# A change to a kernel

A Trainium2 kernel in raw Bass for eight cores. Each change is traced through the code before it is run; then its result is given, and at the end why.

## The inputs

From the reference program:

~~~python
D_MODEL = 2048
BATCH = 4
SEQ = 4096
DEPTH = 1
DEC_BATCH = 2
DEC_SEQ = 8192
D_MIX = D_MODEL
C_CONV = D_MIX // 2
CONV_WIDTH = 31
HEAD_DIM = 128
N_HEADS = (D_MIX - C_CONV) // HEAD_DIM
N_KV_HEADS = 2
GROUP = N_HEADS // N_KV_HEADS
WINDOW = 128
BLOCK = 128
ROPE_THETA = 10000.0
NORM_EPS = 1e-6
LN_EPS = 1e-5
D_ATTN = N_HEADS * HEAD_DIM
D_KV = N_KV_HEADS * HEAD_DIM
SPLITS = (C_CONV, C_CONV, C_CONV, D_ATTN, D_KV, D_KV, D_ATTN)
D_IN_PROJ = 3 * C_CONV + 2 * D_ATTN + 2 * D_KV
def setup_inputs(seed: int = 0) -> dict:
    key = jax.random.key(seed)
    ks = jax.random.split(key, 14)
    f32 = jnp.float32
    return {
        "x_prompt": jax.random.normal(ks[0], (BATCH, SEQ, D_MODEL), f32),
        "x_sample": jax.random.normal(ks[1], (DEC_BATCH, DEC_SEQ, D_MODEL), f32),
        "norm_g": 1.0 + 0.02 * jax.random.normal(ks[2], (DEPTH, D_MODEL), f32),
        "w_in": jax.random.normal(ks[3], (DEPTH, D_MODEL, D_IN_PROJ), f32) * D_MODEL ** -0.5,
        "w_dw": jax.random.normal(ks[4], (DEPTH, CONV_WIDTH, C_CONV), f32) * CONV_WIDTH ** -0.5,
        "b_dw": 0.02 * jax.random.normal(ks[5], (DEPTH, C_CONV), f32),
        "conv_ln_g": 1.0 + 0.02 * jax.random.normal(ks[6], (DEPTH, C_CONV), f32),
        "conv_ln_b": 0.02 * jax.random.normal(ks[7], (DEPTH, C_CONV), f32),
        "w_pw": jax.random.normal(ks[8], (DEPTH, C_CONV, C_CONV), f32) * C_CONV ** -0.5,
        "attn_sink": jax.random.normal(ks[9], (DEPTH, N_HEADS), f32),
        "w_out": jax.random.normal(ks[10], (DEPTH, D_MIX, D_MODEL), f32) * D_MIX ** -0.5,
        "final_norm_g": 1.0 + 0.02 * jax.random.normal(ks[11], (D_MODEL,), f32),
    }
~~~

## The kernel

This version passes the check below. Parts that the changes do not touch are left out, as marked.

~~~python
import math
from contextlib import ExitStack
import numpy as np
import concourse.bass as bass
import concourse.mybir as mybir
from concourse.bass_utils import run_bass_kernel_spmd
F32 = mybir.dt.float32
BF16 = mybir.dt.bfloat16
ALU = mybir.AluOpType
AF = mybir.ActivationFunctionType
NCORES = 8
D = 2048
OWN = 4096
STREAM = OWN + 256
NT = 8
# ... lines 16 to 20 left out
RING_BASE, HT_BASE, CONST_BASE, ZONE = 16512, 98432, 131200, 134400
# ... lines 22 to 42 left out
        return -1, n - 4
    return (n - 6) // 4 + 1, (n - 6) % 4
def ht_ready(j):
# ... lines 46 to 54 stand in the diff
def ln0_chunk(t):
    c, odd = divmod(t - LN0_FIRST, 2)
    return c if 0 <= c < 8 and not odd else None
def wave1_order(j):
    if j < NT - 1:
        return [(kind, i) for i in range(8) for kind in ("cg", "cv")]
    o = []
    for i in range(4):
        o.extend([("cg", i), ("cv", 2 * i), ("cv", 2 * i + 1)])
    return o + [("cg", i) for i in range(4, 8)]
# ... lines 65 to 69 left out
def tensor_order():
# ... lines 71 to 73 left out
    def attention(t, part):
        n = t - LAG
        if part == 0 and 0 <= n < 64:
            o.extend([("sc", n, hh) for hh in range(4)])
        if part == 1:
            if 2 <= n < 66:
# ... lines 80 to 88 stand in the diff
        if s == 0:
            o.extend([("k", j, 0), ("k", j, 1)])
        elif s == 1:
            o.extend([("v", j, 0), ("v", j, 1)])
        else:
            o.extend([("val", j, s - 2), ("glu", j, s - 2)])
            if (j, s) == HALO:
                o.extend([("kh", 0), ("kh", 1), ("vh",)])
            if j == 0:
                o.append(("vgh", s - 2))
        for n in fronts(j, s):
            if n < 10:
                front(n)
# ... lines 102 to 118 stand in the diff
            attention(TAIL_PW[oc], 0)
            attention(TAIL_PW[oc], 1)
# ... lines 121 to 151 stand in the diff
    for j, s in W0_ORDER:
        if s == 0:
            o.extend([("k", j, 0), ("k", j, 1)])
        elif s > 1:
            o.append(("glu", j, s - 2))
# ... lines 157 to 184 left out
def slot_last_fill(L):
    if L == 0:
        return ("k", NT - 1, 1)
    if L == 1:
        return ("v", NT - 1, 1)
    if L < 10:
        return ("glu", NT - 1, L - 2)
    if L < 14:
        return ("cg", NT - 1, 2 * (L - 10) + 1)
    h = (L - 14) // 2
    return ("q", 56 + 2 * h + 1) if L % 2 == 0 else ("ag", 56 + 2 * h + 1)
def build_nc():
# ... lines 197 to 204 left out
    cs_d = nc.dram_tensor("cs", [128, 2, STREAM], F32, kind="ExternalInput").ap()
# ... lines 206 to 214 left out
    bank_of, fill_before, unit_value = bank_plan()
# ... lines 216 to 223 left out
    with ExitStack() as es:
        at = lambda name, off, shape, dt: nc.alloc_sbuf_tensor_at(name, shape, dt, offset=off)
        sem = lambda name: es.enter_context(nc.semaphore(name))
        ps = lambda name, shape, dt: es.enter_context(nc.psum_tensor(name, shape, dt))
        C, Z = CONST_BASE, ZONE
# ... lines 229 to 235 stand in the diff
        ssq = at("ssq", C + 1792, [128, 8], F32)
        ssqc = at("ssqc", C + 1824, [128, 8], F32)
        ssq2 = at("ssq2", C + 1856, [128, 4], F32)
        mhalf = at("mhalf", C + 1888, [128, 1], F32)
        mx = [at(f"mx{i}", C + 1920 + 32 * i, [128, 4], F32) for i in range(2)]
# ... lines 241 to 257 left out
        S = [at(f"S{i}", Z + 75264 + 8704 * i, [128, 8, 32, 17], BF16) for i in range(2)]
        xin4 = xin + [at(f"xinb{i}", Z + 75264 + 8704 * i, [128, D], F32) for i in range(2)]
        Tb = [at(f"Tb{i}", Z + 8192 + 16384 * i, [128, 32, 2, 128], BF16) for i in range(2)]
        Tc = [at(f"Tc{i}", Z + 40960 + 4096 * i, [128, 64, 32], BF16) for i in range(2)]
        hx = [at(f"hx{i}", Z + 49152 + 8704 * i, [128, NT, 32, 17], BF16) for i in range(2)]
# ... lines 263 to 268 stand in the diff
        kwin = [at(f"kwin{i}", Z + 49152 + 8192 * i, [128, 2, 768], BF16) for i in range(2)]
        vwin = [at(f"vwin{i}", Z + 52224 + 8192 * i, [128, 6, 256], BF16) for i in range(2)]
        PT = [at(f"PT{i}", Z + (63488, 91808)[i], [128, 3, 512], BF16) for i in range(2)]
        mixA = [at(f"mixA{i}", Z + 66560 + 4096 * i, [128, 4, 512], BF16) for i in range(2)]
        sc = at("sc", Z + 74752, [128, 4, 385], F32)
        P = [at(f"P{i}", Z + 80928 + 3136 * i, [128, 4, 392], BF16) for i in range(2)]
        maskb = at("maskb", Z + 87200, [128, 3, 384], F32)
        L0 = RING_BASE + 2 * 8192
# ... lines 277 to 291 stand in the diff
        gfin = at("gfin_sb", Z + 49152, [128, D], F32)
        identf = tt[1]
        banks = [ps(f"bank{i}", [128, 512], F32) for i in range(8)]
        const_in, csh_in, gfin_in, mask_in = sem("const_in"), sem("csh_in"), sem("gfin_in"), sem("mask_in")
# ... lines 296 to 306 left out
        s_out = [[sem(f"s_out{i}_{c}") for c in range(8)] for i in range(2)]
# ... lines 308 to 313 left out
        hc_in = [sem(f"hc_in{i}") for i in range(2)]
        hcp_in, hcp7_in, hcp_out = sem("hcp_in"), sem("hcp7_in"), sem("hcp_out")
        mixc_in = [sem(f"mixc_in{i}") for i in range(2)]
# ... lines 317 to 338 stand in the diff
                return ht_done, a[0] * 2 + a[1] + 1
            if kind in ("k", "kh", "q"):
                return rope_cos, rope_n[key] + 1
            if kind in ("v", "vh"):
# ... lines 343 to 353 left out
            if kind == "sc":
                return masked_done, 4 * a[0] + a[1] + 1
            if kind == "pt":
                return pt_done, 2 * a[0] + a[1] + 1
# ... lines 358 to 364 stand in the diff
        def t_user(key):
            kind, a = key[0], key[1:]
            if kind in ("k", "kh"):
                return krope_done, krope_n[key] + 1
            if kind in ("glu", "vgh"):
                return glu_done, glu_n[key] + 1
            if kind == "cg":
                return cgate_done, 8 * a[0] + a[1] + 1
            if kind == "q":
                return qrope_done, a[0] + 1
            if kind == "ag":
# ... lines 376 to 382 stand in the diff
            return xin[n % 2], xin_in[n % 2], 16 * (n // 2)
        def wait_slot_free(e, L):
            if L >= RING:
                e.wait_ge(pe_unit, unit_value[slot_last_fill(L - RING)])
        block = es.enter_context(nc.Block())
        @block.sync
        def _(e):
# ... lines 390 to 581 left out
            for j in range(NT):
# ... lines 583 to 594 left out
                if j == NT - 1:
                    e.wait_ge(hc_out[0], 64)
                    e.wait_ge(hc_out[1], 48)
                    e.wait_ge(pe_unit, unit_value[("cg", NT - 1, 5)])
                    e.dma_start(out=hcp[:, 0:7, :], in_=hc_d[0, :, 0:7, :]).then_inc(hcp_in, 16)
# ... lines 600 to 605 stand in the diff
            e.wait_ge(hc_out[1], 64)
            load_win(1)
# ... lines 608 to 659 left out
        def _(e):
            def load_w(L):
                wait_slot_free(e, L)
                e.dma_start(out=wsb[L % RING][:, :], in_=wsl[L, :, :]).then_inc(w_in_sem[L % RING], 16)
# ... lines 664 to 703 left out
            for j, s in W0_ORDER:
# ... lines 705 to 713 left out
                if j == NT - 1:
                    if s == 1:
# ... lines 716 to 718 left out
                        for i in range(2):
                            e.memset(Tb[i][:, :, :, :].rearrange("p a s t -> p (a s t)").bitcast(F32), 0.0).then_inc(tb_zero, 1)
# ... lines 721 to 724 left out
                        spread(1)
                        load_tc(3)
# ... lines 727 to 743 stand in the diff
            e.wait_ge(tb_done, 32)
            for n in range(32):
                e.wait_ge(fin_ms, n + 1)
                e.tensor_tensor(out=ssq2[:, n % 4:n % 4 + 1], in0=ssq2[:, n % 4:n % 4 + 1], in1=mhalf[:, 0:1], op=ALU.pow).then_inc(fin_pow, 1)
        @block.tensor
        def _(e):
            def claim(key):
                if fill_before[key] is not None:
                    s, v = emptied(fill_before[key])
                    e.wait_ge(s, v)
                return banks[bank_of[key]]
# ... lines 755 to 757 left out
            def transpose_x(n):
                e.wait_ge(xn_done, n + 1)
                for u in range(2):
                    pb = claim(("ht", n, u))[:, :].bitcast(BF16)
                    for i in range(8):
                        ins = e.transpose(out=pb[:, i * 128:(i + 1) * 128], in_=xn[n % 2][:, (8 * u + i) * 128:(8 * u + i + 1) * 128], identity=identb[:, :])
                    ins.then_inc(pe_unit, 1)
            def project(key, wt, col, src, t0, n):
                pb = claim(key)
                w3 = wt[:, :].rearrange("p (k c) -> p k c", k=16)
                for k in range(16):
                    ins = e.matmul(pb[:, 0:n], lhsT=w3[:, k, col:col + 128], rhs=src[:, k, t0:t0 + n], start=(k == 0), stop=(k == 15))
                ins.then_inc(pe_unit, 1)
            def value_blocks(key, wt, src, t0):
                pb = claim(key)
                w3 = wt[:, :].rearrange("p (k c) -> p k c", k=16)
                for i in range(2):
                    for k in range(16):
                        ins = e.matmul(pb[:, 256 * i:256 * i + 256], lhsT=src[:, k, t0 + 128 * i:t0 + 128 * i + 128], rhs=w3[:, k, :], start=(k == 0), stop=(k == 15))
# ... lines 777 to 785 left out
            def conv_group(c, g):
                pb = claim(("cv", c, g))
                for i in range(4):
                    a = 4 * g + i
                    e.matmul(pb[:, 128 * i:128 * i + 128], lhsT=Tb[c % 2][:, a, 0, :], rhs=hx[c % 2][:, :, a, 0:16], start=True, stop=False)
                    ins = e.matmul(pb[:, 128 * i:128 * i + 128], lhsT=Tb[c % 2][:, a, 1, :], rhs=hx[c % 2][:, :, a, 1:17], start=False, stop=True)
                ins.then_inc(pe_unit, 1)
            def scores(n):
# ... lines 794 to 796 left out
                for hh in range(4):
                    pb = claim(("sc", n, hh))
                    e.matmul(pb[:, 0:384], lhsT=qT[j % 2][:, 4 * kvh + hh, qb * 128:qb * 128 + 128],
                             rhs=kwin[j % 2][:, kvh, qb * 128:qb * 128 + 384], start=True, stop=True).then_inc(pe_unit, 1)
            def transpose_p(n):
                for g in range(2):
                    pb = claim(("pt", n, g))[:, :].bitcast(BF16)
                    for i in range(2):
                        hh = 2 * g + i
                        e.wait_ge(pnorm_done, 4 * n + hh + 1)
                        for b in range(3):
                            ins = e.transpose(out=pb[:, 256 * b + 128 * i:256 * b + 128 * i + 128], in_=P[n % 2][:, hh, 128 * b:128 * b + 128], identity=identb[:, :])
                    ins.then_inc(pe_unit, 1)
            def values(n):
                j, qb, kvh = unit(n)
                pb = claim(("pv", n))
                e.wait_ge(pt_done, 2 * n + 2)
                for b in range(3):
                    ins = e.matmul(pb[:, :], lhsT=vwin[j % 2][:, qb + b, kvh * 128:kvh * 128 + 128], rhs=PT[n % 2][:, b, :], start=(b == 0), stop=(b == 2))
                ins.then_inc(pe_unit, 1)
            def attention(t, part):
                n = t - LAG
                if part == 0 and 0 <= n < 64:
                    scores(n)
                if part == 1:
                    if 2 <= n < 66:
# ... lines 823 to 838 stand in the diff
                    e.wait_ge(hc_in[0], 16)
                elif oc == 0:
                    e.wait_ge(ln_done, 8 * j + 8)
                pb = claim(("pw", j, oc))
                w8 = wt[:, :].rearrange("p (k c) -> p k c", k=8)
                for k in range(8):
                    ins = e.matmul(pb[:, :], lhsT=w8[:, k, (oc % 4) * 128:(oc % 4) * 128 + 128], rhs=hc[j % 2][:, k, :], start=(k == 0), stop=(k == 7))
                ins.then_inc(pe_unit, 1)
            def output(j, f):
                blk, cg = divmod(f, 4)
                pb = claim(("out", j, f))
                if f == 0:
                    e.wait_ge(pw_done, 8 * j + 8)
                for kh in range(2):
# ... lines 853 to 855 left out
                    for k in range(8):
                        ins = e.matmul(pb[:, :], lhsT=(mixC, mixM)[kh][j % 2][:, k, blk * 128:blk * 128 + 128], rhs=w8[:, k, :], start=(kh == 0 and k == 0), stop=(kh == 1 and k == 7))
# ... lines 858 to 883 left out
            for j in range(NT):
                e.wait_ge(ht_in[j % 2], 16 * (j // 2 + 1))
                for kind, i in wave1_order(j):
                    if kind == "cg":
                        project(("cg", j, i), weights(10 + i // 2), 128 * (i % 2), hT[j % 2], 0, 512)
                    else:
                        if i == 0:
                            e.wait_ge(hx_in[j % 2], 16 * (j // 2 + 1))
# ... lines 892 to 908 stand in the diff
                if oc in TAIL_PW:
                    attention(TAIL_PW[oc], 0)
                    attention(TAIL_PW[oc], 1)
# ... lines 912 to 919 stand in the diff
                    if f == 14 and j + 1 < NT:
                        for oc in range(8):
                            pointwise(j + 1, oc)
        @block.scalar
        def _(e):
            def rms_square(n):
                xb, landed, v = x_home(n)
                e.wait_ge(landed, v)
                if 2 <= n < 12:
                    e.wait_ge(pe_unit, unit_value[("ht", n - 2, 1)])
                elif n >= 12:
                    e.wait_ge(xn_out[n % 2], 16 * ((n - 12) // 2 + 1))
                if n not in DVE_SQUARES:
                    e.activation(out=xn[n % 2][:, :], in_=xb[:, :], func=AF.Square, accum_out=ssq[:, n % 8:n % 8 + 1]).then_inc(fsq_done, 1)
            def rms_scale(n):
                xb, _, _ = x_home(n)
# ... lines 936 to 946 left out
            def swap_halves(key, n):
                pb, t = banks[bank_of[key]], take_th(key)
# ... lines 949 to 951 left out
            def half_tanh(key, c0, n, done):
                t = take_th(key)
                e.wait_ge(pe_unit, unit_value[key])
                e.activation(out=t[:, 0:n], in_=banks[bank_of[key]][:, c0:c0 + n], func=AF.Tanh, scale=0.5).then_inc(done, 1)
# ... lines 956 to 958 left out
            def exps(n):
                e.wait_ge(nm_done, n + 1)
                if n >= 2:
                    e.wait_ge(pe_unit, unit_value[("pt", n - 2, 1)])
# ... lines 963 to 965 left out
            def normalise(n):
                e.wait_ge(rden_done, n + 1)
                for hh in range(4):
                    e.activation(out=P[n % 2][:, hh, 0:384], in_=P[n % 2][:, hh, 0:384], func=AF.Copy, scale=rden[n % 2][:, hh:hh + 1]).then_inc(pnorm_done, 1)
            def pt_copy(n):
                for g in range(2):
                    e.wait_ge(pe_unit, unit_value[("pt", n, g)])
                    if n >= 2 and g == 0:
# ... lines 974 to 998 stand in the diff
                    t, t1 = take_th(key), tt[tt_n[key] % 2]
                else:
                    t, t1 = th0, tt0
                    if c > 0:
                        e.wait_ge(ln_done, c)
                e.wait_ge(ln_pre, 8 * j + c + 1)
                e.activation(out=t[:, :], in_=t1[:, :], func=AF.Tanh, bias=hl[:, 8 + c:9 + c], scale=hl[:, c:c + 1]).then_inc(ln_tanh, 1)
                e.wait_ge(ln_tanh, 8 * j + c + 1)
                e.activation(out=t1[:, :], in_=t1[:, :], func=AF.Identity, bias=cv[:, LN_B + c:LN_B + c + 1], scale=cv[:, LN_G + c:LN_G + c + 1]).then_inc(ln_aff, 1)
            def final_square(j, f):
                blk, cg = divmod(f, 4)
# ... lines 1010 to 1034 left out
            for j, s in W0_ORDER:
# ... lines 1036 to 1043 left out
                else:
# ... lines 1045 to 1049 left out
                    if j == 0:
                        half_tanh(("vgh", s - 2), 32, 32, glu_tanh)
                for n in scaled_fronts(j, s):
                    rms_square(n)
# ... lines 1054 to 1080 stand in the diff
                        w2_step(TAIL_OUT[f])
        @block.vector
        def _(e):
# ... lines 1084 to 1096 left out
            def norm_gain(n):
# ... lines 1098 to 1101 left out
                dst = hTe if j < 0 else hT[j % 2]
# ... lines 1103 to 1141 left out
            def glu_halo(c):
                key = ("vgh", c)
                t, pb = th[th_n[key] % 2], banks[bank_of[key]]
# ... lines 1145 to 1147 left out
            def polyphase(j, c):
                last = glu_n[("vgh", c) if j == 0 else ("glu", j, c)]
# ... lines 1150 to 1157 left out
            def conv_gate(j, oc):
                if j > 0:
                    e.wait_ge(cg_out[oc // 4], 16 * j)
                key = ("cg", j, oc)
                e.wait_ge(cg_tanh, 8 * j + oc + 1)
                e.scalar_tensor_tensor(out=cgs[:, oc, :], in0=th[th_n[key] % 2][:, :], scalar=1.0, in1=banks[bank_of[key]][:, :],
                                       op0=ALU.add, op1=ALU.mult).then_inc(cgate_done, 1)
# ... lines 1165 to 1170 stand in the diff
                                       op0=ALU.mult, op1=ALU.add).then_inc(cve_done, 1)
            def conv_back(c):
                e.wait_ge(cve_done, 8 * c + 8)
                if c >= 2:
                    e.wait_ge(hc_out[c % 2], 16 * (c // 2))
                elif c == 1:
                    e.wait_ge(pe_unit, unit_value[slot_last_fill(9)])
# ... lines 1178 to 1183 stand in the diff
                    e.wait_ge(cs2_in[j % 2], 16 * (j // 2 + 1))
                    if j >= 2:
                        e.wait_ge(pe_unit, unit_value[("sc", 8 * (j - 2) + 7, 3)])
                rope(("q", t), 512, cs2[j % 2], qT[j % 2][:, s, :], qrope_done)
            def ag_gate(t):
# ... lines 1189 to 1193 left out
                e.scalar_tensor_tensor(out=ag[j % 2][:, s, :], in0=th[th_n[key] % 2][:, :], scalar=1.0, in1=banks[bank_of[key]][:, :],
                                       op0=ALU.add, op1=ALU.mult).then_inc(aggate_done, 1)
# ... lines 1196 to 1227 left out
            def w2_step(t):
# ... lines 1229 to 1240 left out
                    inverse_sum(n - 1)
                if 0 <= n < 64:
# ... lines 1243 to 1268 stand in the diff
                    t1 = tt0
                    if c > 0:
                        e.wait_ge(ln_done, n)
                e.tensor_tensor(out=t1[:, :], in0=h[:, c, :], in1=lnr[:, :], op=ALU.mult).then_inc(ln_mul, 1)
                e.wait_ge(ln_mul, n + 1)
                e.tensor_tensor(out=t1[:, :], in0=t1[:, :], in1=lnm[:, :], op=ALU.add).then_inc(ln_pre, 1)
            def ln_second(j, c):
# ... lines 1276 to 1278 left out
                e.scalar_tensor_tensor(out=ln_home(j)[0][:, c, :], in0=t2[:, :], scalar=1.0, in1=t1[:, :],
                                       op0=ALU.add, op1=ALU.mult).then_inc(ln_done, 1)
# ... lines 1281 to 1287 left out
            def residual(j, f):
                blk, cg = divmod(f, 4)
# ... lines 1290 to 1295 left out
                e.tensor_tensor(out=rc, in0=rc, in1=banks[bank_of[("out", j, f)]][:, :], op=ALU.add).then_inc(res_done, 1)
            def final(n):
                e.wait_ge(fin_sq, 4 * n + 4)
# ... lines 1299 to 1301 left out
                e.tensor_reduce(out=s, in_=ssqc[:, 4 * (n % 2):4 * (n % 2) + 4], op=ALU.add, axis=mybir.AxisListType.X).then_inc(fin_sum, 1)
                e.wait_ge(fin_sum, n + 1)
                e.tensor_scalar(out=s, in0=s, scalar1=1.0 / D, scalar2=1e-6, op0=ALU.mult, op1=ALU.add).then_inc(fin_ms, 1)
                e.wait_ge(fin_pow, n + 1)
                rb = r[rbuf(n)]
                for c0, c1 in ((0, 2048),) if n < 31 else ((0, 1024), (1024, 2048)):
                    e.scalar_tensor_tensor(out=rb[:, c0:c1], in0=rb[:, c0:c1], scalar=s, in1=gfin[:, c0:c1], op0=ALU.mult, op1=ALU.mult).then_inc(fin_done, 1)
# ... lines 1309 to 1315 stand in the diff
            for n in (0, 2):
                mean_square(n)
# ... lines 1318 to 1346 left out
            for j in range(NT):
                for kind, i in wave1_order(j):
                    if kind == "cg":
# ... lines 1350 to 1364 stand in the diff
                    w2_step(TAIL_PW[oc])
            for j in range(NT):
# ... lines 1367 to 1376 stand in the diff
                                ln_second(j + 1, f - 5)
                        if f == 11:
# ... lines 1379 to 1388 left out
def _slot(m):
    K, C = m.shape
    nk = K // 128
    return np.ascontiguousarray(m.reshape(nk, 128, C).transpose(1, 0, 2)).reshape(128, nk * C)
def _build_slots(w_in, w_pw, w_out):
    sl = np.empty((NSLOT, 128, 4096), np.float32)
    V, GL, CG, Q, K, VV, AG = 0, 1024, 2048, 3072, 4096, 4352, 4608
# ... lines 1396 to 1472 left out
~~~

## The check

Each version is built for the chip and then run in the instruction-level simulator with its race detector on. The run must end, and the outputs must be finite and agree with the reference within bounds. A version can fail by a data race, a semaphore race, a deadlock, NaN or inf, wrong values, a read of memory that it has not written, or a refusal by the build. The simulator fills memory that was never written with NaN and refuses most reads of bytes that still belong to an earlier tile. The race detector takes semaphore waits and drains, with what follows from them, as order. Queue order serves between TensorE's matmuls and transposes, except in the row-tile case below; on another engine it does not order a compute instruction's write after an earlier compute instruction's read, whatever the distance. It also counts as data races, when nothing orders them, two engines on one PSUM bank and 32-partition quadrant, reads included; two matmuls from different row tiles of one tiling mode into one bank and quadrant; and two Pool instructions in which different Q7 cores both read or both write the same 16 partitions, the cores being counted from each operand's start partition. A wait on an engine's compute instruction covers its earlier compute instructions. Most reads of SBUF or PSUM bytes last written under another tensor's name are refused, padding included.

## Change 1, to the kernel above

~~~diff
--- before.py
+++ after.py
@@ -46,9 +46,7 @@
     return (8, 20)[j] if j < 2 else 20 + 16 * (j - 1)
 LAG = 5
 AHEAD = 4
-STAT_STEP = 3
-def stat_pairs(t):
-    return {STAT_STEP: ((0, 1), (2, 3)), STAT_STEP + 1: ((4, 5), (6, 7))}.get(t, ((), ()))
+JOIN_STEP, SPLIT_STEP, SPREAD_STEP = 1, 2, 4
 LN0_FIRST = 6
 TAIL_PW = {1: 68, 3: 69, 5: 70, 7: 71}
 TAIL_OUT = {0: 72}
@@ -80,9 +78,8 @@
                 o.extend([("pt", n - 2, 0), ("pt", n - 2, 1)])
             if 3 <= n < 67:
                 o.append(("pv", n - 3))
-    def stats(j, cs):
-        if 0 in cs:
-            o.extend([("s1", j), ("s2", j)])
+    def stats(j):
+        o.extend([("s1", j), ("s2", j)])
     for n in range(4):
         front(n)
     for j, s in W0_ORDER:
@@ -102,17 +99,14 @@
     for j in range(NT):
         o.extend([(kind, j, i) for kind, i in wave1_order(j)])
     for t in range(64 + AHEAD):
-        a, b = stat_pairs(t)
         if t < 64:
             o.append(("q", t))
-        stats(0, a)
+        if t == SPREAD_STEP:
+            stats(0)
         attention(t, 0)
         if t >= AHEAD:
             o.append(("ag", t - AHEAD))
-        stats(0, b)
         attention(t, 1)
-        if t == STAT_STEP + 1:
-            o.append(("release", 0))
     for oc in range(8):
         o.append(("pw", 0, oc))
         if oc in TAIL_PW:
@@ -121,31 +115,19 @@
     for j in range(NT):
         for f in range(16):
             o.append(("out", j, f))
-            if f < 4 and j + 1 < NT:
-                stats(j + 1, (2 * f, 2 * f + 1))
+            if f == 1 and j + 1 < NT:
+                stats(j + 1)
             if j == 0 and f in TAIL_OUT:
                 attention(TAIL_OUT[f], 0)
                 attention(TAIL_OUT[f], 1)
-            if f == 4 and j + 1 < NT:
-                o.append(("release", j + 1))
             if f == 14 and j + 1 < NT:
                 o.extend([("pw", j + 1, oc) for oc in range(8)])
     return o
 def bank_plan():
-    bank, before, value, last, done, b, held = {}, {}, {}, {}, 0, 7, set()
-    for key in tensor_order():
-        if key[0] == "release":
-            held.clear()
-            continue
-        b = (b + 1) % 8
-        while b in held:
-            b = (b + 1) % 8
-        bank[key], before[key], last[b] = b, last.get(b), key
-        if key[0] in ("s1", "s2"):
-            held.add(b)
-        else:
-            done += 1
-            value[key] = done
+    bank, before, value, last = {}, {}, {}, {}
+    for n, key in enumerate(tensor_order()):
+        bank[key], before[key], value[key] = n % 8, last.get(n % 8), n + 1
+        last[n % 8] = key
     return bank, before, value
 def th_order():
     o = []
@@ -229,7 +211,7 @@
         wsb = [at(f"ws{i}", RING_BASE + 8192 * i, [128, 4096], BF16) for i in range(RING)]
         hT = [at(f"hT{i}", HT_BASE + 16384 * i, [128, 16, 512], BF16) for i in range(2)]
         identb = at("identb", C, [128, 128], BF16)
-        onesln = at("onesln", C + 256, [128, 128], BF16)
+        onesb = at("onesb", C + 256, [128, 128], BF16)
         cv = at("cv", C + 512, [128, NV], F32)
         hl = at("hl", C + 1696, [128, 16], F32)
         sinks = at("sinks", C + 1760, [128, 8], F32)
@@ -263,6 +245,13 @@
         ys = at("ys", Z + 66560, [128, 32, 128], BF16)
         hcs = [at("hcs0", Z + 75264, [128, 4096], BF16), at("hcs1", RING_BASE + 9 * 8192, [128, 4096], BF16)]
         cgs = at("cgs", Z + 83456, [128, 8, 512], BF16)
+        sqs = at("sqs", RING_BASE + 8 * 8192, [128, 32, 128], BF16)
+        acc = at("acc", Z + 91648, [128, 2, 128], F32)
+        part = at("part", Z + 92672, [128, 2, 128], F32)
+        rot = at("rot", Z + 75264, [128, 3, 256], F32)
+        rn = at("rn", Z + 78336, [128, 2, 128], F32)
+        terms = at("terms", C + 672, [128, 2, 128], BF16)
+        delta = at("delta", C + 1184, [128, 32], BF16)
         qT = [at(f"qT{i}", Z + 8192 + 16384 * i, [128, 8, 512], BF16) for i in range(2)]
         ag = [at(f"ag{i}", Z + 16384 + 16384 * i, [128, 8, 512], BF16) for i in range(2)]
         cs2 = [at(f"csb{i}", Z + 40960 + 4096 * i, [128, 2, 512], F32) for i in range(2)]
@@ -277,15 +266,13 @@
         hcp = at("hcp", L0, [128, 8, 512], BF16)
         lnm0 = at("lnm0", L0 + 8192, [128, 512], F32)
         lnr0 = at("lnr0", L0 + 10240, [128, 512], F32)
-        lnv0 = at("lnv0", L0 + 12288, [128, 512], F32)
-        sq0 = [at(f"sqa{i}", L0 + 14336 + 1024 * i, [128, 512], BF16) for i in range(2)]
+        sp0 = [at(f"spa{i}", L0 + 14336 + 1024 * i, [128, 512], BF16) for i in range(2)]
         tt0 = at("ttl", L0 + 12288, [128, 512], F32)
         th0 = at("thl", L0 + 14336, [128, 512], F32)
         hc = [at("hc0", HT_BASE, [128, 8, 512], BF16), at("hc1", Z + 40960, [128, 8, 512], BF16)]
         lnm1 = at("lnm1", HT_BASE + 24576, [128, 512], F32)
         lnr1 = at("lnr1", HT_BASE + 26624, [128, 512], F32)
-        lnv1 = at("lnv1", HT_BASE + 28672, [128, 512], F32)
-        sq1 = [at(f"sqb{i}", HT_BASE + 30720 + 1024 * i, [128, 512], BF16) for i in range(2)]
+        sp1 = [at(f"spb{i}", HT_BASE + 30720 + 1024 * i, [128, 512], BF16) for i in range(2)]
         mixC = [at("mixC0", HT_BASE + 8192, [128, 8, 512], BF16), at("mixC1", Z + 24576, [128, 8, 512], BF16)]
         mixM = [at("mixM0", HT_BASE + 16384, [128, 8, 512], BF16), at("mixM1", Z + 32768, [128, 8, 512], BF16)]
         r = [at(f"r{i}", Z + (8192, 16384, 74752)[i], [128, D], F32) for i in range(3)]
@@ -317,22 +304,24 @@
         mixm_in = [sem(f"mixm_in{i}") for i in range(2)]
         r_in = [sem(f"r_in{i}") for i in range(3)]
         y_out = [sem(f"y_out{i}") for i in range(3)]
-        pe_unit, stat_done = sem("pe_unit"), sem("stat_done")
+        rot_in = sem("rot_in")
+        pe_unit = sem("pe_unit")
         dsq_done, xtr_done = sem("dsq_done"), sem("xtr_done")
         const_done, ms_done, ht_done, glu_done, tr_done = sem("const_done"), sem("ms_done"), sem("ht_done"), sem("glu_done"), sem("tr_done")
         rope_cos, rope_sin, krope_done, qrope_done = sem("rope_cos"), sem("rope_sin"), sem("krope_done"), sem("qrope_done")
         cgate_done, cve_done, trb_done = sem("cgate_done"), sem("cve_done"), sem("trb_done")
         aggate_done, sink_set, masked_done, max_done, nm_done = sem("aggate_done"), sem("sink_set"), sem("masked_done"), sem("max_done"), sem("nm_done")
         rden_done, pnorm_done, ogate_done = sem("rden_done"), sem("pnorm_done"), sem("ogate_done")
-        stat_a, lnstat_done, lnv_done, lnm_done = sem("stat_a"), sem("lnstat_done"), sem("lnv_done"), sem("lnm_done")
+        red_done, acc_done = [sem(f"red_done{i}") for i in range(2)], [sem(f"acc_done{i}") for i in range(2)]
+        delta_set, join_done, var_done, split_done, spread_set = sem("delta_set"), sem("join_done"), sem("var_done"), sem("split_done"), sem("spread_set")
         ln_mul, ln_pre, ln_aff, ln_done = sem("ln_mul"), sem("ln_pre"), sem("ln_aff"), sem("ln_done")
         pw_done, res_done, fin_sum, fin_ms, fin_done = sem("pw_done"), sem("res_done"), sem("fin_sum"), sem("fin_ms"), sem("fin_done")
         fsq_done, xn_done, glu_tanh, swap_done, v_done = sem("fsq_done"), sem("xn_done"), sem("glu_tanh"), sem("swap_done"), sem("v_done")
         cg_tanh, ag_tanh, exp_done, pt_done = sem("cg_tanh"), sem("ag_tanh"), sem("exp_done"), sem("pt_done")
-        hc_sq_done, lnv_ln, lnr_done, ln_tanh, fin_sq = sem("hc_sq_done"), sem("lnv_ln"), sem("lnr_done"), sem("ln_tanh"), sem("fin_sq")
+        ysq_done, spread_out, ln_tanh, fin_sq = sem("ysq_done"), sem("spread_out"), sem("ln_tanh"), sem("fin_sq")
         pms_done = sem("pms_done")
         mhalf_set, pow_done, fin_pow, tail_done = sem("mhalf_set"), sem("pow_done"), sem("fin_pow"), sem("tail_done")
-        tb_zero, tb_done = sem("tb_zero"), sem("tb_done")
+        tb_zero, tb_done, rstd_done = sem("tb_zero"), sem("tb_done"), sem("rstd_done")
         def emptied(key):
             kind, a = key[0], key[1:]
             if kind == "ht":
@@ -358,7 +347,7 @@
             if kind == "pv":
                 return ogate_done, a[0] + 1
             if kind in ("s1", "s2"):
-                return lnstat_done, a[0] + 1
+                return spread_out, 2 * a[0] + (1 if kind == "s1" else 2)
             if kind == "pw":
                 return pw_done, 8 * a[0] + a[1] + 1
             return res_done, 16 * a[0] + a[1] + 1
@@ -376,7 +365,7 @@
                 return aggate_done, a[0] + 1
             return ln_done, 8 * a[0] + a[1] + 1
         def ln_home(j):
-            return (hcp, lnm0, lnr0, lnv0, sq0) if j == 0 else (hc[j % 2], lnm1, lnr1, lnv1, sq1)
+            return (hcp, lnm0, lnr0, sp0) if j == 0 else (hc[j % 2], lnm1, lnr1, sp1)
         def x_home(n):
             if n < 4:
                 return xin4[n], xin_in[n], 16
@@ -600,6 +589,11 @@
                     e.wait_ge(trb_done, 4 * j + 1)
                     e.dma_start(out=hcp[:, 7, :], in_=hcs[j % 2][:, 0:512]).then_inc(hcp7_in, 16)
                     store_hc(j)
+                    for i in range(2):
+                        e.wait_ge(acc_done[i], 32)
+                    for k in range(1, 4):
+                        e.dma_start(out=rot[0:128 - 32 * k, k - 1, :], in_=acc[32 * k:128, :, :].rearrange("p s v -> p (s v)")).then_inc(rot_in, 16)
+                        e.dma_start(out=rot[128 - 32 * k:128, k - 1, :], in_=acc[0:32 * k, :, :].rearrange("p s v -> p (s v)")).then_inc(rot_in, 16)
                 e.wait_ge(cgate_done, 8 * j + 8)
                 e.dma_start(out=cg_d[j, :, 4:8, :], in_=cgs[:, 4:8, :]).then_inc(cg_out[1], 16)
                 load_hx(j + 2)
@@ -727,17 +721,21 @@
                     if s < 4:
                         load_w(RING + s)
             for j in range(NT):
-                if j < 5:
+                if j < 4:
                     e.wait_ge(pe_unit, unit_value[("cg", j, 0)])
                     load_w(14 + j)
                 if j == NT - 1:
+                    e.wait_ge(acc_done[1], 32)
+                    load_w(18)
+                    load_w(20)
                     e.wait_ge(hc_out[1], 64)
                     e.wait_ge(hcp7_in, 16)
                     load_w(19)
-                    load_w(20)
                     load_w(21)
                 spread(j + 2)
                 load_tc(j + 4)
+            e.wait_ge(var_done, 3)
+            e.tensor_tensor(out=rn[:, 0, :], in0=part[:, 0, :], in1=mhalf[:, 0:1].to_broadcast([128, 128]), op=ALU.pow).then_inc(rstd_done, 1)
             e.wait_ge(hcp_out, 16)
             for L in range(22, NSLOT):
                 load_w(L)
@@ -823,16 +821,12 @@
                         transpose_p(n - 2)
                     if 3 <= n < 67:
                         values(n - 3)
-            def statistics(j, chunks):
-                h, _, _, _, sq = ln_home(j)
-                for c in chunks:
-                    if c == 0:
-                        claim(("s1", j))
-                        claim(("s2", j))
-                    e.wait_ge(hc_sq_done, 8 * j + c + 1)
-                    e.matmul(banks[bank_of[("s1", j)]][:, :], lhsT=onesln[:, :], rhs=h[:, c, :], start=(c == 0), stop=(c == 7))
-                    ins = e.matmul(banks[bank_of[("s2", j)]][:, :], lhsT=onesln[:, :], rhs=sq[c % 2][:, :], start=(c == 0), stop=(c == 7))
-                    ins.then_inc(stat_done, 1)
+            def statistics(j):
+                sp = ln_home(j)[3]
+                for i, key in enumerate((("s1", j), ("s2", j))):
+                    pb = claim(key)
+                    e.wait_ge(spread_set, 2 * j + i + 1)
+                    e.matmul(pb[:, :], lhsT=onesb[0:96, :], rhs=sp[i][0:96, :], start=True, stop=True).then_inc(pe_unit, 1)
             def pointwise(j, oc):
                 wt = weights(22 + oc // 4)
                 if oc == 0 and j == 0:
@@ -892,17 +886,16 @@
                             e.wait_ge(tb_done, 4 * j + 4)
                         conv_group(j, i)
             for t in range(64 + AHEAD):
-                a, b = stat_pairs(t)
                 if t < 64:
                     j, s = divmod(t, 8)
                     e.wait_ge(ht_in[j % 2], 64 + 16 * (j // 2 + 1))
                     project(("q", t), weights(14 + 2 * (s // 2)), 128 * (s % 2), hT[j % 2], 0, 512)
-                statistics(0, a)
+                if t == SPREAD_STEP:
+                    statistics(0)
                 attention(t, 0)
                 if t >= AHEAD:
                     j, s = divmod(t - AHEAD, 8)
                     project(("ag", t - AHEAD), weights(15 + 2 * (s // 2)), 128 * (s % 2), hT[j % 2], 0, 512)
-                statistics(0, b)
                 attention(t, 1)
             for oc in range(8):
                 pointwise(0, oc)
@@ -912,8 +905,8 @@
             for j in range(NT):
                 for f in range(16):
                     output(j, f)
-                    if f < 4 and j + 1 < NT:
-                        statistics(j + 1, (2 * f, 2 * f + 1))
+                    if f == 1 and j + 1 < NT:
+                        statistics(j + 1)
                     if j == 0 and f in TAIL_OUT:
                         attention(TAIL_OUT[f], 0)
                         attention(TAIL_OUT[f], 1)
@@ -974,25 +967,21 @@
                         e.wait_ge(pe_unit, unit_value[("pv", n - 2)])
                     e.activation(out=PT[n % 2][:, :, 256 * g:256 * g + 256],
                                  in_=banks[bank_of[("pt", n, g)]][:, :].bitcast(BF16)[:, 0:768].rearrange("p (b x) -> p b x", b=3), func=AF.Copy).then_inc(pt_done, 1)
-            def squares(j, chunks):
-                h, _, _, _, sq = ln_home(j)
-                for c in chunks:
-                    n = 8 * j + c
-                    if c == 0 and j == 0:
-                        e.wait_ge(hcp_in, 16)
-                    elif c == 7 and j == 0:
-                        e.wait_ge(hcp7_in, 16)
-                    elif c == 0:
-                        e.wait_ge(hc_in[j % 2], 16 * (j // 2 + 1))
-                    if n >= 2:
-                        e.wait_ge(stat_done, n - 1)
-                    e.activation(out=sq[c % 2][:, :], in_=h[:, c, :], func=AF.Square).then_inc(hc_sq_done, 1)
-            def inverse_deviation(j):
-                _, _, lnr, lnv, _ = ln_home(j)
-                e.wait_ge(lnv_done, j + 1)
-                e.activation(out=lnv[:, :], in_=lnv[:, :], func=AF.Ln).then_inc(lnv_ln, 1)
-                e.wait_ge(lnv_ln, j + 1)
-                e.activation(out=lnr[:, :], in_=lnv[:, :], func=AF.Exp, scale=-0.5).then_inc(lnr_done, 1)
+            def conv_squares(c, i):
+                n = 4 * c + i
+                if n == 0:
+                    e.wait_ge(pe_unit, unit_value[slot_last_fill(8)])
+                if n >= 4:
+                    e.wait_ge(acc_done[1], n - 3)
+                e.wait_ge(cve_done, 8 * c + 2 * i + 2)
+                e.activation(out=sqs[:, 8 * i:8 * i + 8, :], in_=ys[:, 8 * i:8 * i + 8, :], func=AF.Square).then_inc(ysq_done, 1)
+            def spread_copy(j):
+                _, lnm, lnr, _ = ln_home(j)
+                if j > 1:
+                    e.wait_ge(ln_pre, 8 * j)
+                for key, dst in ((("s1", j), lnr), (("s2", j), lnm)):
+                    e.wait_ge(pe_unit, unit_value[key])
+                    e.activation(out=dst[:, :], in_=banks[bank_of[key]][:, :], func=AF.Copy).then_inc(spread_out, 1)
             def ln_silu(j, c):
                 key = ("ln", j, c)
                 if j > 0:
@@ -1054,27 +1043,30 @@
                 for n in scaled_fronts(j, s):
                     rms_scale(n)
             for j in range(NT):
-                for oc in range(8):
-                    half_tanh(("cg", j, oc), 0, 512, cg_tanh)
+                due = None
+                for kind, i in wave1_order(j):
+                    if kind == "cg":
+                        half_tanh(("cg", j, i), 0, 512, cg_tanh)
+                    if due is not None:
+                        conv_squares(j, due)
+                        due = None
+                    if kind == "cv" and i % 2 == 1:
+                        due = i // 2
+                if due is not None:
+                    conv_squares(j, due)
             for t in range(64 + AHEAD):
-                squares(0, stat_pairs(t)[0])
                 w2_step(t)
-                squares(0, stat_pairs(t)[1])
-                if t == STAT_STEP + 1:
-                    inverse_deviation(0)
+                if t == SPREAD_STEP:
+                    spread_copy(0)
             for oc in range(8):
                 if oc in TAIL_PW:
                     w2_step(TAIL_PW[oc])
             for j in range(NT):
-                if j + 1 < NT:
-                    squares(j + 1, (0, 1))
                 for f in range(16):
                     final_square(j, f)
                     if j + 1 < NT:
-                        if f < 3:
-                            squares(j + 1, (2 * f + 2, 2 * f + 3))
-                        if f == 3:
-                            inverse_deviation(j + 1)
+                        if f == 1:
+                            spread_copy(j + 1)
                         if 4 <= f <= 11:
                             ln_silu(j + 1, f - 4)
                     if j == 0 and f in TAIL_OUT:
@@ -1165,6 +1157,9 @@
             def conv_out(c, g):
                 key = ("cv", c, g)
                 e.wait_ge(trb_done, 4 * c)
+                if c > 0:
+                    e.wait_ge(ysq_done, 4 * (c - 1) + g // 2 + 1)
+                    e.wait_ge(acc_done[0], 4 * c)
                 e.wait_ge(pe_unit, unit_value[key])
                 e.scalar_tensor_tensor(out=ys[:, 4 * g:4 * g + 4, :], in0=banks[bank_of[key]][:, :].rearrange("p (a v) -> p a v", a=4), scalar=0.5,
                                        in1=cv[:, B_DW + 32 * c + 4 * g:B_DW + 32 * c + 4 * g + 4].unsqueeze(2).to_broadcast([128, 4, 128]),
@@ -1178,6 +1173,62 @@
                 for i in range(4):
                     e.transpose(out=hcs[c % 2][:, 1024 * i:1024 * i + 1024].rearrange("p (v t) -> p v t", t=32),
                                 in_=ys[:, :, 32 * i:32 * i + 32].rearrange("p a v -> p v a")).then_inc(trb_done, 1)
+            def strip_sum(which, c, i):
+                n = 4 * c + i
+                if which == 0:
+                    e.wait_ge(cve_done, 8 * c + 2 * i + 2)
+                else:
+                    e.wait_ge(ysq_done, n + 1)
+                src = (ys, sqs)[which][:, 8 * i:8 * i + 8, :].rearrange("p a v -> p v a")
+                if n == 0:
+                    e.tensor_reduce(out=acc[:, which, :], in_=src, op=ALU.add, axis=mybir.AxisListType.X).then_inc(acc_done[which], 1)
+                    return
+                e.wait_ge(acc_done[which], n)
+                e.tensor_reduce(out=part[:, which, :], in_=src, op=ALU.add, axis=mybir.AxisListType.X).then_inc(red_done[which], 1)
+                e.wait_ge(red_done[which], n)
+                e.tensor_tensor(out=acc[:, which, :], in0=acc[:, which, :], in1=part[:, which, :], op=ALU.add).then_inc(acc_done[which], 1)
+            def join_sums():
+                for q in range(3):
+                    e.tensor_copy(out=delta[32 * q:32 * q + 32, :], in_=identb[32 * q:32 * q + 32, 32 * q:32 * q + 32]).then_inc(delta_set, 1)
+                e.wait_ge(rot_in, 96)
+                both = acc[:, :, :].rearrange("p s v -> p (s v)")
+                for k in range(3):
+                    if k > 0:
+                        e.wait_ge(join_done, k)
+                    e.tensor_tensor(out=both, in0=both, in1=rot[:, k, :], op=ALU.add).then_inc(join_done, 1)
+                e.wait_ge(join_done, 3)
+                e.tensor_scalar(out=both, in0=both, scalar1=1.0 / 1024.0, scalar2=None, op0=ALU.mult).then_inc(join_done, 1)
+                e.wait_ge(join_done, 4)
+                e.tensor_tensor(out=part[:, 0, :], in0=acc[:, 0, :], in1=acc[:, 0, :], op=ALU.mult).then_inc(var_done, 1)
+                e.wait_ge(var_done, 1)
+                e.tensor_tensor(out=part[:, 0, :], in0=acc[:, 1, :], in1=part[:, 0, :], op=ALU.subtract).then_inc(var_done, 1)
+                e.wait_ge(var_done, 2)
+                e.tensor_scalar(out=part[:, 0, :], in0=part[:, 0, :], scalar1=1e-5, scalar2=None, op0=ALU.add).then_inc(var_done, 1)
+            def split_terms():
+                e.wait_ge(rstd_done, 1)
+                e.scalar_tensor_tensor(out=rn[:, 1, :], in0=acc[:, 0, :], scalar=-1.0, in1=rn[:, 0, :], op0=ALU.mult, op1=ALU.mult).then_inc(split_done, 1)
+                e.wait_ge(split_done, 1)
+                e.tensor_copy(out=terms[:, :, :], in_=rn[:, :, :]).then_inc(split_done, 1)
+                e.wait_ge(split_done, 2)
+                e.tensor_tensor(out=rn[:, :, :], in0=rn[:, :, :], in1=terms[:, :, :], op=ALU.subtract).then_inc(split_done, 1)
+                e.wait_ge(split_done, 3)
+                e.tensor_copy(out=terms[32:64, :, :], in_=rn[32:64, :, :]).then_inc(split_done, 1)
+                e.tensor_copy(out=terms[64:96, :, :], in_=rn[64:96, :, :]).then_inc(split_done, 1)
+                e.wait_ge(split_done, 5)
+                e.tensor_tensor(out=rn[64:96, :, :], in0=rn[64:96, :, :], in1=terms[64:96, :, :], op=ALU.subtract).then_inc(split_done, 1)
+                e.wait_ge(split_done, 6)
+                e.tensor_copy(out=terms[64:96, :, :], in_=rn[64:96, :, :]).then_inc(split_done, 1)
+            def spread_terms(j):
+                sp = ln_home(j)[3]
+                e.wait_ge(split_done, 7)
+                e.wait_ge(delta_set, 3)
+                for i in range(2):
+                    if j > 1:
+                        e.wait_ge(pe_unit, unit_value[("s1", "s2")[i], j - 1])
+                        e.wait_ge(spread_set, 2 * (j - 1) + i + 1)
+                    e.tensor_tensor(out=sp[i][0:96, :].rearrange("p (v t) -> p v t", t=32),
+                                    in0=terms[0:96, i, 16 * j:16 * j + 16].unsqueeze(2).to_broadcast([96, 16, 32]),
+                                    in1=delta[0:96, :].unsqueeze(1).to_broadcast([96, 16, 32]), op=ALU.mult).then_inc(spread_set, 1)
             def q_rope(t):
                 j, s = divmod(t, 8)
                 if s == 0:
@@ -1243,26 +1294,17 @@
                     row_max(n)
                 if ln0_chunk(t) is not None:
                     ln_first(0, ln0_chunk(t))
-            def ln_statistics(j):
-                _, lnm, _, lnv, _ = ln_home(j)
-                b1, b2 = banks[bank_of[("s1", j)]], banks[bank_of[("s2", j)]]
-                e.wait_ge(stat_done, 8 * j + 8)
-                e.wait_ge(ln_done, 8 * j)
-                e.tensor_copy(out=lnm[:, :], in_=b1[:, :]).then_inc(stat_a, 1)
-                e.wait_ge(stat_a, 2 * j + 1)
-                e.tensor_tensor(out=lnv[:, :], in0=b1[:, :], in1=lnm[:, :], op=ALU.mult).then_inc(stat_a, 1)
-                e.wait_ge(stat_a, 2 * j + 2)
-                e.tensor_tensor(out=lnv[:, :], in0=b2[:, :], in1=lnv[:, :], op=ALU.subtract).then_inc(lnstat_done, 1)
-                e.wait_ge(lnstat_done, j + 1)
-                e.tensor_scalar(out=lnv[:, :], in0=lnv[:, :], scalar1=1e-5, scalar2=None, op0=ALU.add).then_inc(lnv_done, 1)
-            def ln_mean(j):
-                _, lnm, lnr, _, _ = ln_home(j)
-                e.wait_ge(lnr_done, j + 1)
-                e.scalar_tensor_tensor(out=lnm[:, :], in0=lnm[:, :], scalar=-1.0, in1=lnr[:, :], op0=ALU.mult, op1=ALU.mult).then_inc(lnm_done, 1)
-                e.wait_ge(lnm_done, j + 1)
             def ln_first(j, c):
-                h, lnm, lnr, _, _ = ln_home(j)
+                h, lnm, lnr, _ = ln_home(j)
                 n = 8 * j + c
+                if j == 0 and c == 0:
+                    e.wait_ge(hcp_in, 16)
+                if j == 0 and c == 7:
+                    e.wait_ge(hcp7_in, 16)
+                if j > 0 and c == 0:
+                    e.wait_ge(hc_in[j % 2], 16 * (j // 2 + 1))
+                if c == 0:
+                    e.wait_ge(spread_out, 2 * j + 2)
                 if j > 0:
                     t1 = take_tt(("ln", j, c))
                 else:
@@ -1309,7 +1351,7 @@
             tail_n = ordinals([(j, s - 2) for j, s in W0_ORDER if s >= 2 and j < NT - 1])
             e.wait_ge(const_in, 32)
             e.tensor_copy(out=identb[:, :], in_=identf[:, 0:128])
-            e.memset(onesln[:, :], 1.0 / 1024.0)
+            e.memset(onesb[:, :], 1.0)
             e.tensor_scalar(out=sinks[:, :], in0=cv[:, SINK:SINK + 8], scalar1=1.0 / SCALE, scalar2=None, op0=ALU.mult)
             e.tensor_scalar(out=hl[:, :], in0=cv[:, LN_G:LN_G + 16], scalar1=0.5, scalar2=None, op0=ALU.mult).then_inc(const_done, 1)
             e.wait_ge(const_done, 1)
@@ -1350,15 +1392,21 @@
                         conv_gate(j, i)
                     else:
                         conv_out(j, i)
+                        if i % 2 == 1:
+                            if i > 1:
+                                strip_sum(1, j, i // 2 - 1)
+                            strip_sum(0, j, i // 2)
                         if i == 7:
                             conv_back(j)
+                            strip_sum(1, j, 3)
             e.wait_ge(trb_done, 32)
             for t in range(64 + AHEAD):
                 w2_step(t)
-                if t == STAT_STEP + 1:
-                    ln_statistics(0)
-                if t == STAT_STEP + 2:
-                    ln_mean(0)
+                if t == JOIN_STEP:
+                    join_sums()
+                if t == SPLIT_STEP:
+                    split_terms()
+                    spread_terms(0)
             for oc in range(8):
                 pw_gate(0, oc)
                 if oc in TAIL_PW:
@@ -1367,10 +1415,8 @@
                 for f in range(16):
                     residual(j, f)
                     if j + 1 < NT:
-                        if f == 3:
-                            ln_statistics(j + 1)
-                        if f == 4:
-                            ln_mean(j + 1)
+                        if f == 0:
+                            spread_terms(j + 1)
                         if 4 <= f <= 11:
                             ln_first(j + 1, f - 4)
                             if f > 4:
~~~

### Trace

1. The hunks in order.
 - Constants: `stat_pairs` gives way to JOIN/SPLIT/SPREAD_STEP = 1, 2, 4.
 - `tensor_order`/`bank_plan`: s1 and s2 become ordinary units; held banks and "release" go.
 - Tensors: `onesb`, `sqs`, `acc`, `part`, `rot`, `rn`, `terms`, `delta`, `sp0`, `sp1`; `lnv` and `sq` go.
 - Semaphores: eight go; `rot_in`, `red_done`, `acc_done`, `join_done`, `var_done`, `split_done`, `spread_set`, `ysq_done`, `spread_out`, `rstd_done` and `delta_set` come.
 - SP: six `rot` DMAs at j=7.
 - Pool: weight 18 is delayed, and a pow writes `rn`.
 - PE: two K=96 matmuls per tile.
 - ACT: `conv_squares`, `spread_copy`.
 - DVE: extra `conv_out` waits, `strip_sum`, `join_sums`, `split_terms`, `spread_terms`, and waits in `ln_first`.

2. Arithmetic. `conv_back` transposes 32x32 blocks, so a partition of `ys` is 32q+t, `a` is a channel and v a strip of 32 tokens. Summing over `a`, eight chunks and four quadrants gives 1024 channels. `rot` with k=1..3 brings the other three quadrants to each partition, and 1/1024 follows. `split_terms` leaves the high, middle and low bf16 parts in partition groups 0, 1, 2. `delta` is the 32x32 identity in each group, so the ones-matmul over 96 partitions returns rn[t, 16j+v] at column 32v+t. The values come out right; the reduce and the adds write F32.

3. Strip counters. For n=0, `acc_done[which]` becomes 1 with no `red_done`. For n=1 the waits are acc_done>=1, then red_done>=1. For n=31 they are 31 and 31, ending at 32. Each `part` write waits for the add that read the old value. `conv_squares` n=4 waits acc_done[1]>=1, so strip 0 of `sqs` has been read. `conv_out(1,0)` waits ysq_done>=1 and acc_done[0]>=4, so `ys` is free. These close.

4. Can wave 1 lock up? At j=7, ACT does the tanh of cg4 before squares 3, while DVE does `strip_sum(1,7,3)` before gate 4. The cg4 tanh needs the th buffer of cg2, whose gate DVE has issued earlier, and cg4's bank last held cv2, eight units back. No cycle. For j<7 squares 0 follow the cg2 tanh and DVE needs them only at cv3. SP's wait for acc_done 32 needs `conv_back(7)`, which needs hc_out[1]>=48, from earlier chunks.

5. `sqs` is ring slot 8. Its first write waits `slot_last_fill(8)` = ("glu",7,6). Weight 18 refills the slot after acc_done[1]>=32, which covers the last read. Weight 20 takes slot 0, guarded by ("cg",7,1). Closed.

6. `terms` is C+672..C+1184 and `delta` C+1184..C+1248, inside `cv` (C+512..C+1696): columns 40 to 183. The value of B_DW is left out; its 256 columns fit as 40..295. Their last reads are in `conv_out`, before the wait trb_done>=32. No foreign read shows in the printed uses if that layout holds.

7. `rot` (Z+75264..78336) and `rn` (..79360) lie on `hcs0` and later under `sc`. SP has waited hc_out[0]>=64 before the `rot` DMAs. DVE begins with `sc` for n=0 at t=5 by the LAG; `spread_terms` has waited split_done>=7 at t=2. The lines that set the sink column are left out. The join waits the full 96 = 6x16 of `rot_in`, and a full count means that the data has landed, as the Trainium skill's DMA page says.

8. Units and banks. The PE program issues s1 and s2 at t=4 after q4 and at f=1 after the output, as `tensor_order` does. ag1 is eight units behind s1 and claims spread_out>=1. `spread_copy(2)` waits ln_pre>=16, the last read of tile 1's `lnm1`. `sp1` for j=2 waits the PE units of tile 1. `sp0` shares bytes with `th0`, but ACT waits on s2 before its copy and writes `th0` only afterwards. Closed. The Pool pow has SBUF operands only, legal for that engine.

9. `acc` is Z+91648..92672 and `part` Z+92672..93696. Neighbours in bytes:
 - `cgs`: 83456+8192 = 91648, touching but not overlapping.
 - `S[1]`: 83968+8704 = 92672, so `acc` lies on chunk 7 of `S[1]`. The waits on `s_out` before wave 1 on DVE are left out. `conv_gate(0,0)` already overwrites S bytes with no wait of its own, so an unprinted wait exists; its extent is not visible.
 - `PT[1]`: 91808..94880. ACT writes it for n=1 after scores, max and exps that depend on later DVE work, which covers the join and split.
 - `maskb`: 87200 + 3·384·4 = 91808. This runs 160 bytes past the start of `acc`.

10. Following the last one: the 160 bytes are `acc[:, 0, 0:40]`, the sums and then means of strips 0 to 39. They are live from the first strip until `split_terms` reads `acc[:, 0, :]` at t=2. `maskb` is loaded by a DMA counted on `mask_in`, in time for the first masked scores at t=5. Its issuing line is left out and the diff leaves it unchanged. Before the change its bytes had been only `cgs` and `S[1]`, so its natural condition is that the last `cg_d` store has finished.

11. Could that condition order it after the split? The j=7 store of `cgs[:, 4:8, :]` now follows SP's waits acc_done>=32 and the issue of the six `rot` DMAs. The strip sums are therefore ordered before it. The in-place adds at t=1 and the reads at t=2 are not: SP goes on to `hc_out[1]` and `load_win(1)` without waiting on `join_done` or `split_done`. No printed line ties the mask load to those. Only some unrelated unprinted wait on later DVE work could, and the mask is needed only three steps later. If the mask lands first, the join also overwrites mask bytes; if between, the means of strips 0 to 39 are spoilt.

12. Remaining: `hcp_in`, `hcp7_in` and `hc_in` moved from `squares` to `ln_first`, the new first reader. The removed semaphores have no printed remaining user. The Pool's var_done>=3 wait delays weights 22 on, which nothing at t<=2 needs.

13. Weighing: arithmetic, counters, banks and slots close. The one collision with no closing line is `maskb`'s last 160 bytes against `acc`, a DMA write against DVE reads and writes; the race detector would be expected to meet that first. A foreign-name read is the second form of the same fault. A pass needs an unprinted order between the mask load and the split. A data race is the forecast.

Verdict before the run: it fails with a data race (chance of passing: 40 in 100).

### Result

The version failed with a data race.

~~~text
RaceCondition: Single-core race (core 0)
WRITE(maskb_132) without proper synchronization with prior op WRITE(acc_109) which is DVE instruction #702, but this WRITE is only synchronized with DVE instructions through #690. The current op is SDMA packets on HWDGE queue of SP (qSPDynamicHW) engines 0,1,2,3,4,5,6,7,8,9,10,11,12,13,14,15 (#313 on engine 0).
Prior Instruction I-19377 : DVE TensorTensor out=[dt.float32@acc_109_set:[[256, 128], [1, 256]]] in=[dt.float32@acc_109_set:[[256, 128], [1, 256]], dt.float32@rot_111_set+512:[[768, 128], [1, 256]]] op=AluOpType.add  update:S[join_done]++1
Current Instruction I-768 :  SP DMACopy out=[dt.float32@maskb_132_set:[[1152, 128], [1, 1152]]] in=[dt.float32@masks_set:[[1152, 128], [1, 1152]]] queue=qSPDynamicHW mode=Copy oob_is_err=True cce_op=AluOpType.bypass single_packet=False ant_dge_precooked=True  update:S[mask_in]+=16
~~~

## Trying a fix

Steps 9 to 11 found it: `maskb` ends at Z+91808, 160 bytes into `acc`. Prior DVE #702, the `join_sums` add reading rot+512 (k=2), lies beyond #690, the last DVE instruction ordering SP's mask load. Separate addresses suffice; an SP wait could block loads DVE needs.

~~~diff
--- before.py
+++ after.py
@@ -247,6 +247,6 @@
         cgs = at("cgs", Z + 83456, [128, 8, 512], BF16)
         sqs = at("sqs", RING_BASE + 8 * 8192, [128, 32, 128], BF16)
-        acc = at("acc", Z + 91648, [128, 2, 128], F32)
-        part = at("part", Z + 92672, [128, 2, 128], F32)
+        acc = at("acc", Z + 91808, [128, 2, 128], F32)
+        part = at("part", Z + 92832, [128, 2, 128], F32)
         rot = at("rot", Z + 75264, [128, 3, 256], F32)
         rn = at("rn", Z + 78336, [128, 2, 128], F32)
~~~

`acc` now starts where `maskb` ends, and `part` ends at Z+93856, inside the span of `PT[1]`, which ends at Z+94880, so no space is added. `PT[1]` is first written after the split, which waits for `rstd_done`. The newly used bytes are Z+93696 to Z+93856; an unprinted earlier tensor there is a small risk. A fault in the later split or spread that this race hid is the larger one. Chance of passing: 81 in 100.

The patched version passed the check.

The run confirms that moving `acc` past `maskb` removes the race; the patched version was not run on a chip. It cures the fault by placement, adds no wait and gives up no part of the change. It adds 160 bytes of overlap between `acc` and `PT[1]`, from 864 to 1024; `part` lay wholly inside `PT[1]` before and still does. That an SP wait "could block loads DVE needs" was a guess at left-out lines and stays untested. No other printed place needs mending.

## Why change 1 failed

The rule is that two tensors may share bytes only where their conflicting uses are ordered, across engines and between compute and a DMA by waits and drains and what follows from them, and the Trainium skill's overview says that engines meet only through semaphores. Before the change the printed layouts put only finished users under the mask, likely covered by SP's wait for its own `cgs` stores. A chip would be exposed too: the mask may land on live means, or the join may spoil mask bytes (not run).

The trace in hindsight. Steps 9 to 11 decided it, by the byte ends and the missing tie from SP to the join or split.

Step 10 is false in "its bytes had been only `cgs` and `S[1]`": `xinb1` covers Z+83968..92160, so it held all of those bytes from 87200 to 91808 that `S[1]` did. This does not touch the finding.

Step 11 inferred the mask's place from unprinted lines; the message bears out the missing order. Step 6 rested on the unprinted B_DW, step 7 on the unprinted sink writes, and step 9 on unprinted `s_out` waits. The patched version keeps the layouts of steps 6 and 7, still shares bytes between `acc` and `S[1]`, and passes in the simulator. No second fault showed.

To carry over. When a change places a scratch buffer at a hand-picked offset, compare its span with that of every other tensor, not just the one it adjoins. Then check that the buffer's first write is ordered after the last use of whatever held the shared bytes, and that every later write to them, a DMA load included, is ordered after the buffer's last use.
